# A change to a kernel

A Trainium2 kernel in raw Bass. Each change is traced through the code before it is run; then its result is given, and at the end why.

## The inputs

From the reference program:

~~~python
D_MODEL = 1024
BATCH = 1
SEQ = 1024
DEPTH = 1
DEC_BATCH = 8
DEC_SEQ = 4
PAST_LEN = 4096
PAGE_SIZE = 128
C_CONV = D_MODEL
CONV_WIDTH = 31
N_HEADS = 8
QK_NOPE = 128
QK_ROPE = 64
V_DIM = 128
Q_LORA = 384
KV_LORA = 256
ROPE_THETA = 10000.0
Q_BLOCK = 128
ATTN_SCALE = (QK_NOPE + QK_ROPE) ** -0.5
D_FF = 2816
FFN_CONV_WIDTH = 3
DN_ALPHA = (2.0 * DEPTH) ** 0.25
DN_BETA = (8.0 * DEPTH) ** -0.25
LN_EPS = 1e-5
RMS_EPS = 1e-6
SPLIT_Q = 2 * C_CONV
SPLIT_KV = SPLIT_Q + Q_LORA
SPLIT_KR = SPLIT_KV + KV_LORA
SPLIT_GATE = SPLIT_KR + QK_ROPE
IN_WIDTH = SPLIT_GATE + 2 * D_MODEL
POOL_NUM, POOL_DEN = 5, 4
kernel_name = 'hybrid_conformer_mla_convffn_deepnorm_step'
~~~

The reference program's inputs, by name, type and shape:

~~~text
x_prompt: float32 [1, 1024, 1024]
x_sample: float32 [8, 4, 1024]
cache_kv_latent: float32 [1, 320, 128, 256]
cache_k_rope: float32 [1, 320, 128, 64]
state_conv: float32 [1, 8, 30, 1024]
state_ffn_conv: float32 [1, 8, 2, 5632]
page_table: int32 [8, 32]
w_in: float32 [1, 1024, 4800]
b_in: float32 [1, 4800]
conv_dw_w: float32 [1, 31, 1024]
conv_dw_b: float32 [1, 1024]
conv_ln_g: float32 [1, 1024]
conv_ln_b: float32 [1, 1024]
w_conv_out: float32 [1, 1024, 1024]
q_norm_g: float32 [1, 384]
w_uq: float32 [1, 384, 1536]
kv_norm_g: float32 [1, 256]
w_uk: float32 [1, 256, 8, 128]
w_uv: float32 [1, 256, 8, 128]
w_mla_out: float32 [1, 1024, 1024]
w_mix_out: float32 [1, 1024, 1024]
ln1_g: float32 [1, 1024]
ln1_b: float32 [1, 1024]
w_up: float32 [1, 1024, 5632]
ffn_dw_w: float32 [1, 3, 5632]
ffn_dw_b: float32 [1, 5632]
w_down: float32 [1, 2816, 1024]
ln2_g: float32 [1, 1024]
ln2_b: float32 [1, 1024]
~~~

## The kernel

This version passes the check below. Parts that the changes do not touch are left out, as marked.

~~~python
from contextlib import ExitStack
import numpy as np
import concourse.bass as bass
from concourse import mybir
F32 = mybir.dt.float32
F32R = mybir.dt.float32r
BF16 = mybir.dt.bfloat16
I32 = mybir.dt.int32
ALU = mybir.AluOpType
ACT = mybir.ActivationFunctionType
AX = mybir.AxisListType
P = 128
D = 1024
S = 1024
NB, NT = 8, 4
NS = NB * NT
T = S + NS
CW = 31
FW = 3
H = 8
DN, DR, DV = 128, 64, 128
QL, KL = 384, 256
# ... lines 23 to 30 left out
C_KR = C_KV + KL
C_G = C_KR + DR
NEG = -1.0e30
MT = D // P
CH = T // 3
# ... lines 36 to 39 left out
V_A, V_GL, V_Q, V_KV, V_KR = 0, 8, 16, 19, 21
V_GA, V_GB, V_CB, V_LG, V_LB, V_QG, V_KG, V_FB = 22, 30, 38, 46, 54, 62, 65, 67
# ... lines 42 to 44 left out
def program(nc, A, O):
    ctx = ExitStack()
    with ctx:
        base0 = (nc.sbuf_base + 63) // 64 * 64
        top = nc.sbuf_usable_end
        def at(name, shape, dt, off):
            size = int(np.prod(shape[1:])) * (2 if dt == BF16 else 4)
            assert base0 + off + size <= top, (name, base0 + off + size, top)
            return nc.alloc_sbuf_tensor_at(name, shape, dt, offset=base0 + off)
        def sem(name):
            return ctx.enter_context(nc.semaphore(name))
        ident = at("ident", [P, P], F32, 0)
# ... lines 57 to 64 left out
        RAW, HL = 2, 4
        R0 = 4480
        wraw = at("wraw", [P, RAW, D], F32, R0)
        whi = at("whi", [P, HL, D], F32R, R0 + 8192)
        wlo = at("wlo", [P, HL, D], F32R, R0 + 24576)
# ... lines 70 to 72 left out
        N2 = N1C + MT
# ... lines 74 to 76 left out
        XB = MT * T * 4
# ... lines 78 to 92 left out
        Z = R1 + 4 * XB
# ... lines 94 to 109 left out
        psx = [ctx.enter_context(nc.psum_tensor(f"ps{n}", [P, 3, 512], F32)) for n in "ab"]
        pst = ctx.enter_context(nc.psum_tensor("pst", [P, 2, 512], F32))
# ... lines 112 to 123 left out
        zbuf = at("zbuf", [P, 6, T], F32, X0)
# ... lines 125 to 133 left out
        qnh = at("qnh", [P, 3, T], F32R, Z)
        rq = at("rq", [P, T], F32, Z + 12672)
        qrt2 = at("qrt2", [P, T], F32, X0 + 54912)
        U0 = X0 + 2 * XB
        orow = [at(f"orow{j}", [P, KL + DR], F32, (Z + 25344, Z + 29888)[j]) for j in range(2)]
# ... lines 139 to 142 left out
        qrf = at("qrf", [P, T], F32, X0 + 63360)
        vt = at("vt", [P, H, T], F32, U0)
        pth = at("pth", [P, 8, 2 * P], F32R, U0 + 33792)
# ... lines 146 to 153 stand in the diff
        cnr = at("cnr", [NS, KL], F32, Z + 27136)
        mnew = at("mnew", [H * NT, NB, NS], F32, Z + 28160)
        cnT = at("cnT", [P, 2, NS], F32, Z + 29184)
        krT = at("krT", [P, NS], F32, Z + 29440)
        idx = at("idx", [P, NB, 4], I32, Z + 29568)
        ptb = at("ptb", [P, NB], I32, Z + 29728)
        part = at("part", [P, 4], F32, Z + 29760)
        nmx = at("nmx", [P, 8], F32, Z + 29792)
        rs = at("rs", [P, 8], F32, Z + 29824)
        rr = at("rr", [P, 8], F32, Z + 29856)
        HT = H * NT
        NTL = PAST // P
        cb = [at(f"cb{j}", [P, NTL, KL], F32, X0 + j * 32768) for j in range(2)]
# ... lines 167 to 189 left out
        lfb = at("lfb", [NB, HT], F32, A0 + 52544)
        rfb = at("rfb", [NB, HT], F32, A0 + 52672)
        ffb = at("ffb", [NB, 4, HT], F32, A0 + 52800)
# ... lines 193 to 198 stand in the diff
        ol = at("ol", [P, 2, H, NS], F32, X0 + 65536)
        wuvp = at("wuvp", [P, 2, H * DV], F32, A0 + 16384)
        vth = at("vth", [P, MT, T], F32R, X0)
        vtl = at("vtl", [P, MT, T], F32R, X0 + XB)
        mgh = at("mgh", [P, MT, T], F32R, U0)
# ... lines 204 to 207 left out
        pfx = at("pfx", [P, 2 * FT, NB, FW - 1], F32, Z + 25344)
        x1h = at("x1h", [P, MT, T], F32R, X0 + XB)
        x1l = at("x1l", [P, MT, T], F32R, U0)
# ... lines 211 to 237 left out
        raw_in = [sem(f"w_raw_in{j}") for j in range(RAW)]
        kr_in = sem("w_kr_in")
        hi_done = sem("w_hi_done")
        lo_done = sem("w_lo_done")
        w_used = sem("w_used")
        free = [sem(f"acc_read_{n}") for n in "ab"]
# ... lines 244 to 265 left out
        orow_t = sem("latent_rows_transposed")
        orow_r = sem("latent_rows_read")
        orow_out = [sem(f"latent_rows_out{j}") for j in range(2)]
        hq_in = sem("head_weights_in")
        proj_done = sem("q_projected")
        proj_hi = sem("head_hi_done")
# ... lines 272 to 274 left out
        mx_done = sem("row_max_done")
# ... lines 276 to 281 left out
        o_read = sem("pv_read")
        va_done = sem("first_values_in_psum")
        v_lo = sem("value_lo_done")
        smp_in = sem("sample_tables_in")
# ... lines 286 to 369 left out
        U2 = list(uses)
# ... lines 371 to 400 left out
        def slot3(t, n):
            return t[:, n % t.shape[1], :].rearrange("p (k c) -> p k c", c=P)
# ... lines 403 to 405 left out
        PVB = (0, 1, 1, 0)
        kr_parts = ((0, 64, 0), (64, 32, 32), (96, 32, 0))
# ... lines 408 to 432 left out
        def y_half(t, n, h):
            b = YB[t]
            if b == "A":
# ... lines 436 to 442 left out
            return psx[i % 2][:, i // 2 % 2, 0:CH]
        TURN = [g + (g >= 4) for g in range(8)]
# ... lines 445 to 450 stand in the diff
            def load(n, src):
                sp.wait_ge(lo_done, n + 1)
                sp.dma_start(slot3(wraw, n % RAW), src).then_inc(raw_in[n % RAW], 16)
            for t in range(9):
                if t == 3:
                    load(0, w_in_v[:, :, 0:P])
                if t == 6:
                    load(1, w_in_v[:, :, D:D + P])
                if t >= 4:
                    sp.wait_ge(x_hi, t - 3)
                if t < 8:
                    sp.dma_start(xrow[t % 4][:, :], A["x_prompt"][0, t * P:(t + 1) * P, :]).then_inc(x_in[t % 4], 16)
                else:
                    sp.dma_start(xrow[0][0:NS, :], A["x_sample"].rearrange("b t c -> (b t) c")).then_inc(x_in[0], 16)
                if t == 0:
                    sp.dma_start(ident[:, :], A["c_ident"]).then_inc(c_in, 16)
            row = lambda v: v.rearrange("l (r p) -> (l r) p", p=P)
            rows = [(0, row(A["b_in"][:, 0:C_KR])), (V_GA, row(A["b_in"][:, C_G:])),
# ... lines 469 to 506 left out
            sp.wait_ge(w_used, N1C + HL)
# ... lines 508 to 510 left out
            sp.dma_start(zbuf[:, 0:5, :], z_d[0:5].rearrange("k p n -> p k n")).then_inc(z_in, 16)
            sp.wait_ge(stg_out[1], 16 * (MT + 4))
            sp.dma_start(gab[1][:, :], ga_d[1]).then_inc(ga_in[1], 16)
            sp.dma_start(zbuf[:, 5, :], z_d[5]).then_inc(z_in, 16)
            sp.dma_start(cs[:, :], A["c_rope"]).then_inc(cs_in, 16)
            with sp.Fori(1, MT // 2) as i:
                for t in range(2):
                    sp.wait_ge(lo_done, 2 * i + (N1C + t + 1))
                    sp.dma_start(slot3(wraw, (N1C + t) % RAW), w_co_v[:, :, bass.ds(i * (2 * P) + t * P, P)]
                                 ).then_inc(raw_in[(N1C + t) % RAW], 16)
            uq = A["w_uq"][0].rearrange("(k p) c -> p k c", p=P)
# ... lines 522 to 536 stand in the diff
            wv = lambda name: A[name].rearrange("l (k p) c -> p (l k) c", p=P)
            w_mla_v, w_up_v = wv("w_mla_out"), wv("w_up")
            w_mix_v = wm_d.rearrange("(k p) c -> p k c", p=P)
            w_dn_v = A["w_down"].rearrange("l (k p) c -> p (l k) c", p=P)
            def w_next(n):
                if n < N4:
                    load(n, w_mla_v[:, :, (n - N3) * P:(n - N3 + 1) * P])
                elif n < N5:
# ... lines 545 to 580 left out
            def ffn_load(g, kind):
                n, ns = blk(g, kind)
                sp.wait_ge(lo_done, n + 1)
                if kind in (DOWN0, DOWN1):
                    cols = slice(0, D // 2) if kind == DOWN0 else slice(D // 2, D)
# ... lines 586 to 588 left out
                else:
                    t = kind in (GATE1, VAL1)
                    c = (P if t else 0) + (F if kind in (VAL0, VAL1) else 0)
                    cols = slice(c, c + P) if g == "first" else bass.ds(g[0] * (4 * P) + (c + 2 * P * (1 + g[1])), P)
# ... lines 593 to 622 left out
        def _(act):
# ... lines 624 to 662 left out
            for m in range(MT):
                s = m % 2
                past = lambda t: 1 if m >= CSUM and t % 2 == 0 else 0
                for t in range(4):
# ... lines 667 to 671 left out
                    if t == 0:
# ... lines 673 to 681 left out
                        nc.scalar.activation(split(g_ext[s][:, HALO:]), acc(0), ACT.Identity,
                                             bias=vec[:, m + V_A:m + V_A + 1]).then_inc(free[0], 1)
# ... lines 684 to 687 left out
                    elif t == 1:
                        nc.scalar.activation(split(sg[s][:, :]), acc(1), ACT.Sigmoid,
                                             bias=vec[:, m + V_GL:m + V_GL + 1]).then_inc(free[1], 1)
# ... lines 691 to 731 left out
            def spread(c):
                act.wait_ge(cl_p, CP[f"b{c}"] + 1)
                part = slice(c * CH, (c + 1) * CH)
                nc.scalar.activation(stat[:, part], pst[:, 0, 0:CH], ACT.Copy)
                step(f"br{c}", nc.scalar.activation(s1[:, part], pst[:, 1, 0:CH], ACT.Copy))
            def swish(m):
# ... lines 738 to 740 left out
                step(f"x{m}", nc.scalar.activation(tmp[m % 2][:, :], u[:, m, :], ACT.Silu, scale=vec[:, V_LG + m:V_LG + m + 1],
                                                   bias=vec[:, V_LB + m:V_LB + m + 1]))
# ... lines 743 to 754 left out
            for m in range(MT):
# ... lines 756 to 758 left out
                if m == 5:
# ... lines 760 to 765 left out
                    act.dma_start(O["conv_p"][0, 0], krow[0:HALO, :]).then_inc(krow_out, 16)
                    for b in range(NB):
                        act.dma_start(O["conv_s"][0, b, HALO - NT:, :], krow[HALO + b * NT:HALO + (b + 1) * NT, :]
# ... lines 769 to 777 left out
                    act.dma_start(gab[m % 2][:, :], ga_d[m + 2]).then_inc(ga_in[m % 2], 16)
            def hi_head(h, s):
# ... lines 780 to 791 stand in the diff
                    j = t % 2
# ... lines 793 to 808 stand in the diff
                nc.scalar.activation(sqb[:, k, :], zbuf[:, k if k < 2 else k + 1, :], ACT.Square).then_inc(rms_sq, 1)
            after_ya(1)
            after_ya(2)
            stat_read("skv", 2, rk[:, :], 1.0 / KL, RMS_EPS)
# ... lines 813 to 815 left out
            for k in range(2):
                act.wait_ge(rms_n, k + 1)
                nc.scalar.activation(ckvh[:, k, :], zbuf[:, k, :], ACT.Copy).then_inc(rms_h, 1)
            after_ya(4)
            act.wait_ge(rms_n, 3)
            nc.scalar.activation(kr2[0:DR, :], zbuf[0:DR, 2, :], ACT.Copy).then_inc(rms_h, 1)
# ... lines 822 to 827 stand in the diff
                nc.scalar.activation(qnh[:, k, :], zbuf[:, k + 3, :], ACT.Copy).then_inc(rms_h, 1)
            latent_rows((2, 3))
# ... lines 830 to 841 stand in the diff
                return i if i < 4 else 4 + 2 * (i - 4)
            def act_project(h, s, piece):
                if piece == "rope":
                    act.wait_ge(orow_r, 10)
                    act.wait_ge(qr_t, 3 * h + 3)
                    nc.scalar.activation(qr2[0:DR, :], qrf[0:DR, :], ACT.Copy).then_inc(proj_hi, 1)
                elif piece == "query":
                    act.wait_ge(proj_done, 2 * h + 2)
                    nc.scalar.activation(split(qh[:, :]), acc(1), ACT.Copy, scale=SCALE).then_inc(proj_hi, 1)
                else:
# ... lines 852 to 871 stand in the diff
                    nb = min(4, q + 1 - 4 * g)
                    act.wait_ge(t_done, 12 * h + (cum(q) + g + 4))
                    act.wait_ge(pv_done, 4 * h + (q // 2 + 1))
                    bank = (cum(q) + g) % 2
                    nc.scalar.activation(pth[:, 4 * g:4 * g + nb, (q % 2) * P:(q % 2 + 1) * P],
                                         pst[:, bank, 0:nb * P].rearrange("p (k n) -> p k n", n=P), ACT.Copy
                                         ).then_inc(pt_hi, 1)
            def act_out(h, a_):
# ... lines 880 to 899 stand in the diff
                    act_project(h + 1, 1 - s, "rope")
                    act_project(h + 1, 1 - s, "query")
                act_prob(h, 7)
                if more:
                    act_project(h + 1, 1 - s, "key")
                act_out(h, 3)
            act.sem_inc(o_read, 2)
            for piece in ("rope", "query", "key"):
# ... lines 908 to 916 stand in the diff
            for r in range(4):
                act.wait_ge(ql_t, r + 1)
# ... lines 919 to 926 left out
            def act_exp(b):
                act.wait_ge(mf_done, 3 * b + 3)
                act.wait_ge(spt_done, b + 1)
                nc.scalar.activation(ex[:, 0:1024], pst[:, :, :].rearrange("p r n -> p (r n)"), ACT.Exp,
                                     bias=nmg[:, bass.ds(b, 1)],
                                     accum_out=lsg[:, 0, bass.ds(b, 1)])
                nc.scalar.activation(ex[:, 1024:], sn[:, :], ACT.Exp, bias=nmg[:, bass.ds(b, 1)],
                                     accum_out=lsg[:, 1, bass.ds(b, 1)]).then_inc(ex_done, 1)
# ... lines 935 to 1136 left out
        def _(pool):
# ... lines 1138 to 1198 left out
            for n in range(N1B + 3, N1C):
                lo(n)
            for n in range(N1C, N2):
# ... lines 1202 to 1212 stand in the diff
                if b:
                    pool.wait_ge(ct_done, 8 * (b - 1) + 2 * g + 1)
                pool.indirect_dma_start(kb[:, 8 * g:8 * g + 8, :].rearrange("p t c -> p (t c)"), None, kr_rows,
                                        bass.IndirectOffsetOnAxis(ap=idx[:, b, g:g + 1], axis=0)).then_inc(k_in[g], 16)
            def gather_latent(b, g):
                if b >= 2:
                    pool.wait_ge(spv_done, 2 * (b - 2) + 1 + g // 2)
                pool.indirect_dma_start(cb[b % 2][:, 8 * g:8 * g + 8, :].rearrange("p t c -> p (t c)"), None, kv_rows,
                                        bass.IndirectOffsetOnAxis(ap=idx[:, b, g:g + 1], axis=0)
# ... lines 1222 to 1227 left out
            pool.wait_ge(orow_out[0], 32 * 5)
            pool.wait_ge(orow_out[1], 32 * 4)
# ... lines 1230 to 1288 left out
        def _(dve):
# ... lines 1290 to 1302 left out
            with dve.Fori(0, MT // 2) as i:
                for s in range(2):
# ... lines 1305 to 1325 left out
                    rows = gs_ext[s][:, :, :]
# ... lines 1327 to 1331 left out
                    for k_ in range(CW):
                        for x in range(2):
                            src = g_ext[s][:, k_ + x * 512:k_ + (x + 1) * 512]
# ... lines 1335 to 1342 left out
                        if k_ == 0:
                            after(k)
                            last = link(nc.vector.reduce_sum(um[:, S:], prod[:, :, :, :].rearrange("p b t k -> p (b t) k"),
                                                             axis=AX.X))
# ... lines 1347 to 1445 left out
            def dve_project(h, s, piece):
                if piece == "rope":
                    dve.wait_ge(proj_done, 2 * h + 1)
                    nc.vector.scalar_tensor_tensor(out=split(qrf[0:DR, :]), in0=psx[0][0:DR, :, 0:CH], scalar=SCALE,
                                                   in1=split(cs[0:DR, :]), op0=ALU.mult, op1=ALU.mult).then_inc(qr_t, 1)
                    nc.vector.scalar_tensor_tensor(out=split(qrt[0:DR, :]), in0=psx[0][DR:P, :, 0:CH], scalar=SCALE,
                                                   in1=split(cs[DR:P, :]), op0=ALU.mult, op1=ALU.mult).then_inc(free[0], 1)
                    dve.wait_ge(free[0], 6 * h + (U2[0] + 2))
                    nc.vector.tensor_tensor(qrf[0:DR, :], qrf[0:DR, :], qrt[0:DR, :], ALU.add).then_inc(qr_t, 1)
                    dve.wait_ge(qr_t, 3 * h + 2)
                    for r in (0, DR):
                        last = nc.vector.tensor_copy(qsr[r:r + DR, bass.ds(h, 1), :].rearrange("p o n -> p (o n)"),
# ... lines 1458 to 1488 stand in the diff
                dve.wait_ge(rr_done, 8 * h + (q + 1))
                n = (q + 1) * P
                nc.vector.tensor_scalar(pbuf[q % 3][:, 0:n], pbuf[q % 3][:, 0:n], rr[:, q:q + 1], None,
                                        ALU.mult).then_inc(p_done, 1)
            def dve_prob(h, q):
                for g in range(cum(q + 1) - cum(q)):
                    nb = min(4, q + 1 - 4 * g)
                    dve.wait_ge(pt_hi, 12 * h + (cum(q) + g + 1))
                    cols = slice((q % 2) * P, (q % 2 + 1) * P)
                    nc.vector.tensor_tensor(ptl[:, 4 * g:4 * g + nb, cols],
# ... lines 1499 to 1515 stand in the diff
                dve_prob(h, 6)
                if more:
                    dve_project(h + 1, 1 - s, "rope_lo")
                    dve_project(h + 1, 1 - s, "query")
                dve_prob(h, 7)
                if more:
                    dve_project(h + 1, 1 - s, "key")
            dve.sem_inc(pt_lo, 2)
            dve.wait_ge(orow_r, 10)
            dve.wait_ge(orow_out[0], 32 * 5)
            for piece in ("rope", "rope_lo", "query", "key"):
                dve_project(0, 0, piece)
            dve.wait_ge(smp_in, 16 * 3)
            for g in range(4):
                nc.vector.tensor_scalar(idx[:, :, g], ptb[:, :], 16.0, part[:, g:g + 1],
# ... lines 1531 to 1539 stand in the diff
                                  hbt(qsr[:, :, :].rearrange("p h n -> p (h n)"))).then_inc(ql_c, 1)
            for j in range(2):
                nc.vector.memset(qc[j][DR:P, 2, :], 0.0).then_inc(qc_done, 1)
                nc.vector.memset(qc[j][0:DR, 3, :], 0.0).then_inc(qc_done, 1)
            nc.vector.memset(krT[DR:P, :], 0.0).then_inc(qc_done, 1)
            nc.vector.memset(sn[:, :], NEG).then_inc(qc_done, 1)
            nc.vector.reduce_sum(sel[:, :], ident[:, :].rearrange("p (r q) -> p q r", q=HT), axis=AX.X).then_inc(ql_c, 1)
            dve.wait_ge(ql_p, 1)
            nc.vector.tensor_copy(qlr[:, 1, :], psx[0][:, 1, 0:KL]).then_inc(ql_c, 1)
            dve.wait_ge(ql_p, 2)
            nc.vector.tensor_copy(qall[:, 0, :, :].rearrange("p b (h t) -> p b h t", h=H),
                                  hbt(pst[:, 0, 0:H * NS])).then_inc(ql_c, 1)
            def queries(b, j):
# ... lines 1553 to 1555 left out
                nc.vector.tensor_copy(qc[j][0:DR, 2, :], at_b(qall[0:DR, 2, bass.ds(b, 1), :])).then_inc(qc_done, 1)
# ... lines 1557 to 1671 left out
            def residual(m, cols, c):
                q = ring[f"mix{m}"][0]
                src = acc(q) if c is None else psx[q][:, c, 0:CH]
# ... lines 1675 to 1895 left out
        def _(pe):
# ... lines 1897 to 2026 left out
            wh, wl = slot3(whi, N1B + 3), slot3(wlo, N1B + 3)
# ... lines 2028 to 2034 left out
            last.then_inc(w_used, 1)
            weighed(N1B + 4, "q1", xh, xl)
            pe.wait_ge(cl_s, CS["br2"])
            for m in range(MT):
                last = nc.tensor.transpose(pst[0:KEEP, m // 4, (m % 4) * P:(m % 4 + 1) * P], keep[:, m, :], ident[:, :])
# ... lines 2040 to 2045 left out
            column_sums(ready("skv"), [sqb[:, 0, :]])
            pe.wait_ge(rms_add, 3)
# ... lines 2048 to 2066 stand in the diff
                steps = [(w, x) for wh, wl, xh_, xl_ in pairs for w, x in ((wh, xh_), (wh, xl_), (wl, xh_))]
                for k, (w, x) in enumerate(steps):
                    r = nc.tensor.matmul(out, w, x, start=first and k == 0, stop=last and k == len(steps) - 1)
                return r
            def project(q, wh, wl, k0, c):
                cols = slice(c * CH, (c + 1) * CH)
                return mm3(psx[q][:, c, 0:CH], [(wh[:, k0 + k, :], wl[:, k0 + k, :], qnh[:, k, cols], qnl[:, k, cols])
                                                for k in range(3)])
            def pe_rope(h, s):
                wh, wl = slot3(whi, N2 + 2 * s), slot3(wlo, N2 + 2 * s)
                pe.wait_ge(lo_done, 2 * h + (N2 + RAW + 1))
                pe.wait_ge(free[0], 6 * h + (U2[0] + 1))
# ... lines 2079 to 2081 left out
            def pe_query(h, s, prev=None):
                wh, wl = slot3(whi, N2 + 2 * s), slot3(wlo, N2 + 2 * s)
                pe.wait_ge(free[1], 5 * h + (U2[1] + 1))
                for c in range(3):
                    if c == 2 and prev is not None:
                        pe.wait_ge(o_read, 4 * prev + 5)
                    last = project(1, wh, wl, 0, c)
                last.then_inc(proj_done, 1)
            def pe_key(h, s):
                wh, wl = slot3(whi, N2 + 2 * s), slot3(wlo, N2 + 2 * s)
                pe.wait_ge(free[0], 6 * h + (U2[0] + 2))
                for c in range(2):
# ... lines 2094 to 2110 stand in the diff
                if i == 0:
# ... lines 2112 to 2124 stand in the diff
                                                start=False, stop=True)
                last.then_inc(s_done, 1)
            def pe_prob(h, q):
                pe.wait_ge(p_done, 8 * h + (q + 1))
                for g in range(cum(q + 1) - cum(q)):
                    pe.wait_ge(pt_lo, 12 * h + (cum(q) + g + 1))
                    for k in range(4 * g, min(4 * g + 4, q + 1)):
# ... lines 2132 to 2183 stand in the diff
                if r >= 2:
                    pe.wait_ge(ql_r, r - 1)
                for v in range(4):
                    h, k = 2 * r + v // 2, v % 2
                    last = nc.tensor.transpose(pst[:, r % 2, v * P:(v + 1) * P], wukp[:, k, h * DN:(h + 1) * DN], ident[:, :])
                last.then_inc(ql_t, 1)
            pe.wait_ge(ql_r, 4)
            pe.wait_ge(free[0], U2[0] + 6 * H + 1)
            pe.wait_ge(free[1], U2[1] + 5 * H + 1)
            pe.wait_ge(o_read, 4 * H + 2)
# ... lines 2194 to 2523 left out
    part = 4 * a + np.arange(4)[None, :]
# ... lines 2525 to 2542 left out
~~~

## The check

Each version is built for the chip and then run in the instruction-level simulator with its race detector on. The run must end, and the outputs must be finite and agree with the reference within bounds. A version can fail by a data race, a semaphore race, a deadlock, NaN or inf, wrong values, a read of memory that it has not written, or a refusal by the build. The simulator fills memory that was never written with NaN and refuses most reads of bytes that still belong to an earlier tile. The race detector takes semaphore waits and drains, with what follows from them, as order. Queue order serves between TensorE's matmuls and transposes, except in the row-tile case below; on another engine it does not order a compute instruction's write after an earlier compute instruction's read, whatever the distance. It also counts as data races, when nothing orders them, two engines on one PSUM bank and 32-partition quadrant, reads included; two matmuls from different row tiles of one tiling mode into one bank and quadrant; and two Pool instructions in which different Q7 cores both read or both write the same 16 partitions, the cores being counted from each operand's start partition. A wait on an engine's compute instruction covers its earlier compute instructions. Most reads of SBUF or PSUM bytes last written under another tensor's name are refused, padding included.

## Change 1, to the kernel above

~~~diff
--- before.py
+++ after.py
@@ -146,8 +146,8 @@
         ptl = at("ptl", [P, 8, 2 * P], F32R, U0 + 41984)
         knh = at("knh", [P, S], F32R, U0 + 50176)
         knl = at("knl", [P, S], F32R, U0 + 54272)
-        vh = at("vh", [P, 8, P], F32R, U0 + 58368)
-        vl = at("vl", [P, 8, P], F32R, U0 + 62464)
+        vh = at("vh", [P, 8, 2, P], F32R, U0 + 58368)
+        vl = [x[:, (N2 + 3) % HL, :].rearrange("p (k n) -> p k n", n=P) for x in (whi, wlo)]
         pbuf = [at(f"pbuf{j}", [P, S], F32, (Z + 16896, Z + 20992, Z + 12672)[j]) for j in range(3)]
         qsn = at("qsn", [P, H, NS], F32, Z + 25088)
         qsr = at("qsr", [P, H, NS], F32, Z + 26112)
@@ -193,6 +193,7 @@
         qall = at("qall", [P, 3, NB, HT], F32, A0 + 55552)
         pn = at("pn", [NS, HT], F32, Z + 31904)
         sel = at("sel", [P, HT], F32, Z + 32032)
+        kr8 = at("kr8", [NS, DR], F32, Z + 31904)
         assert N3 % HL == 2
         wukp = at("wukp", [P, 2, H * DN], F32, X0 + 25344)
         wukT = at("wukT", [P, H, 2, P], F32, A0 + 16384)
@@ -445,6 +446,16 @@
         A_CHUNK, A_PAIR, A_ALL = (1, 3, 4, 5, 6, 8, 9, 11), {0: 2, 2: 7, 3: 10}, 11
         V_CHUNK, V_PAIR, V_ALL = (1, 2, 3, 5, 6, 7, 8, 9), {1: 4}, 9
         W = psx[1][:, 2, :]
+        def key_parts(i):
+            n = (i + 1) * P
+            return [(0, n)] if n <= 512 else [(0, n // 2), (n // 2, n)] if i == 4 else [(0, 512), (512, n)]
+        def score_block(i):
+            n = (i + 1) * P
+            if i == 4:
+                return psx[i % 2][:, 0:2, 0:n // 2]
+            return psx[i % 2][:, :, :].rearrange("p b n -> p (b n)")[:, 0:n]
+        def prob_block(i, x):
+            return x.rearrange("p (b n) -> p b n", b=2) if i == 4 else x
         block = ctx.enter_context(nc.Block())
         @block.sync
         def _(sp):
@@ -522,15 +533,19 @@
             uk = A["w_uk"][0].rearrange("(k p) h n -> p k (h n)", p=P)
             uv = A["w_uv"][0].rearrange("(k p) h n -> p k (h n)", p=P)
             HQ = DN + DR
-            with sp.Fori(0, H) as h:
-                sp.wait_ge(lo_done, 2 * h + (N2 + 1))
-                s0, s1_ = slot3(wraw, N2), slot3(wraw, N2 + 1)
-                sp.dma_start(s0[:, 0:3, :], uq[:, :, bass.ds(h * HQ, DN)]).then_inc(raw_in[0], 16)
-                for c, w, f in kr_parts:
-                    sp.dma_start(s0[:, 3:6, c:c + w], uq[:, :, bass.ds(h * HQ + (DN + f), w)]).then_inc(hq_in, 16)
-                sp.dma_start(s0[:, 6:8, :], uk[:, :, bass.ds(h * DN, DN)]).then_inc(hq_in, 16)
-                sp.wait_ge(lo_done, 2 * h + (N2 + 2))
-                sp.dma_start(s1_[:, 0:2, :], uv[:, :, bass.ds(h * DV, DV)]).then_inc(raw_in[1], 16)
+            with sp.Fori(0, H // 2) as i:
+                for s in range(2):
+                    h = 2 * i + s
+                    sp.wait_ge(lo_done, 2 * h + (N2 + 1))
+                    s0, s1_ = slot3(wraw, N2), wraw[:, (N2 + 1) % RAW, 0:4 * P].rearrange("p (k n) -> p k n", k=2)
+                    sp.dma_start(s0[:, 0:3, :], uq[:, :, bass.ds(2 * i * HQ + s * HQ, DN)]).then_inc(raw_in[0], 16)
+                    for c, w, f in kr_parts:
+                        sp.dma_start(s0[:, 3:6, c:c + w], uq[:, :, bass.ds(2 * i * HQ + (s * HQ + DN + f), w)]).then_inc(hq_in, 16)
+                    sp.dma_start(s0[:, 6:8, :], uk[:, :, bass.ds(2 * i * DN + s * DN, DN)]).then_inc(hq_in, 16)
+                    if s == 0:
+                        sp.wait_ge(lo_done, 2 * h + (N2 + 2))
+                        for k in range(2):
+                            sp.dma_start(s1_[:, k, :], uv[:, k, bass.ds(2 * i * DV, 2 * DV)]).then_inc(raw_in[1], 16)
             q, n = ring["ya7"]
             sp.wait_ge(free[q], n + 2)
             sp.dma_start(wukp[:, :, :], uk).then_inc(wuk_in, 16)
@@ -780,12 +795,11 @@
                 act.wait_ge(raw_in[0], 16 * h + 16 * (N2 // RAW + 1))
                 act.wait_ge(hq_in, 64 * h + 64)
                 act.wait_ge(w_used, 2 * h + (N2 + 1))
-                nc.scalar.activation(whi[:, (N2 + 2 * s) % HL, :], wraw[:, 0, :], ACT.Copy).then_inc(hi_done, 1)
-            def hi_head_v(h, s):
-                act.wait_ge(raw_in[1], 16 * h + 16 * (N2 // RAW + 1))
+                nc.scalar.activation(whi[:, (N2 + 2 * s) % HL, :], wraw[:, 0, :], ACT.Copy).then_inc(hi_done, 1 + s)
+            def hi_head_v(h):
+                act.wait_ge(raw_in[1], 16 * h + 16 * (N2 // RAW + 2))
                 act.wait_ge(w_used, 2 * h + (N2 + 2))
-                nc.scalar.activation(whi[:, (N2 + 1 + 2 * s) % HL, 0:2 * P], wraw[:, 1, 0:2 * P], ACT.Copy
-                                     ).then_inc(hi_done, 1)
+                nc.scalar.activation(whi[:, (N2 + 1) % HL, 0:4 * P], wraw[:, 1, 0:4 * P], ACT.Copy).then_inc(hi_done, 1)
             def latent_rows(ts):
                 for t in ts:
                     n = P if t < 8 else NS
@@ -793,16 +807,19 @@
                     act.wait_ge(orow_t, t + 1)
                     if t >= 2:
                         act.wait_ge(orow_out[j], 32 * (t // 2))
-                    if t == 8:
-                        nc.scalar.activation(cnr[:, :], pst[0:n, j, 0:KL], ACT.Copy)
                     nc.scalar.activation(orow[j][0:n, :], pst[0:n, j, 0:KL + DR], ACT.Copy).then_inc(orow_r, 1)
                     act.wait_ge(orow_r, t + 1)
-                    if t < 8:
-                        dc, dk = O["ckv_p"][0, 0, t * P:(t + 1) * P, :], O["kr_p"][0, 0, t * P:(t + 1) * P, :]
-                    else:
-                        dc, dk = (O[x][0].rearrange("b t c -> (b t) c") for x in ("ckv_s", "kr_s"))
+                    dc, dk = O["ckv_p"][0, 0, t * P:(t + 1) * P, :], O["kr_p"][0, 0, t * P:(t + 1) * P, :]
                     act.dma_start(dc, orow[j][0:n, 0:KL]).then_inc(orow_out[j], 16)
                     act.dma_start(dk, orow[j][0:n, KL:]).then_inc(orow_out[j], 16)
+            def latent_rows_of_samples():
+                for k in range(2):
+                    nc.scalar.activation(cnr[:, k * P:(k + 1) * P], pst[0:NS, k, 320:320 + P], ACT.Copy)
+                nc.scalar.activation(kr8[:, :], pst[0:NS, 0, 448:448 + DR], ACT.Copy).then_inc(orow_r, 1)
+                act.wait_ge(orow_r, 9)
+                dc, dk = (O[x][0].rearrange("b t c -> (b t) c") for x in ("ckv_s", "kr_s"))
+                act.dma_start(dc, cnr[:, :]).then_inc(orow_out[0], 16)
+                act.dma_start(dk, kr8[:, :]).then_inc(orow_out[0], 16)
             after_ya(0)
             act.wait_ge(z_in, 32)
             for k in range(5):
@@ -822,6 +839,9 @@
             nc.scalar.activation(kr2[DR:P, :], zbuf[0:DR, 2, :], ACT.Copy).then_inc(rms_h, 1)
             act.wait_ge(krow_out, 16 * (NB + 1))
             latent_rows((0, 1))
+            act.dma_start(mnew[:, :, :], A["c_new"]).then_inc(smp_in, 16)
+            act.dma_start(part[:, :], A["c_part"]).then_inc(smp_in, 16)
+            act.dma_start(ptb[:, :], A["page_table"]).then_inc(smp_in, 16)
             after_ya(5)
             for k in range(3):
                 act.wait_ge(rms_n, k + 4)
@@ -830,12 +850,10 @@
             after_ya(6)
             latent_rows((4, 5))
             hi_head(0, 0)
-            hi_head_v(0, 0)
+            hi_head_v(0)
             after_ya(7)
-            act.dma_start(mnew[:, :, :], A["c_new"]).then_inc(smp_in, 16)
-            act.dma_start(part[:, :], A["c_part"]).then_inc(smp_in, 16)
-            act.dma_start(ptb[:, :], A["page_table"]).then_inc(smp_in, 16)
-            latent_rows((6, 7, 8))
+            latent_rows((6, 7))
+            latent_rows_of_samples()
             nc.scalar.activation(cnT[:, :, :], zbuf[:, 0:2, S:], ACT.Copy)
             nc.scalar.activation(krT[0:DR, :], zbuf[0:DR, 2, S:], ACT.Copy).then_inc(orow_r, 1)
             def cum(i):
@@ -852,20 +870,19 @@
                     act.wait_ge(w_used, 2 * h + (N2 + HL + 1))
                     nc.scalar.activation(knh[:, :].rearrange("p (b n) -> p b n", b=2), psx[0][:, 0:2, :], ACT.Copy
                                          ).then_inc(proj_hi, 1)
-            def act_values(h, half):
+            def act_values(h, i2, r):
                 act.wait_ge(pv_done, 4 * h + 1)
-                if half:
+                if r < 3:
+                    act.wait_ge(va_done, 3 * i2 + (r + 1))
+                else:
                     act.wait_ge(w_used, 2 * h + (N2 + HL + 2))
-                else:
-                    act.wait_ge(va_done, h + 1)
-                nc.scalar.activation(vh[:, 4 * half:4 * half + 4, :].rearrange("p k n -> p (k n)"), psx[half][:, 2, :], ACT.Copy
+                nc.scalar.activation(vh[:, 2 * r:2 * r + 2, :, :].rearrange("p k e n -> p (k e n)"), psx[r % 2][:, 2, :], ACT.Copy
                                      ).then_inc(proj_hi, 1)
             def act_exp_row(h, i):
                 act.wait_ge(mx_done, 8 * h + (i + 1))
                 act.wait_ge(t_done, 12 * h + (cum(i - 2) + 3 if i >= 3 else (1, 3, 1)[i]))
                 n = (i + 1) * P
-                src = psx[i % 2][:, :, :].rearrange("p b n -> p (b n)")[:, 0:n]
-                nc.scalar.activation(pbuf[i % 3][:, 0:n], src, ACT.Exp, bias=nmx[:, i:i + 1],
+                nc.scalar.activation(prob_block(i, pbuf[i % 3][:, 0:n]), score_block(i), ACT.Exp, bias=nmx[:, i:i + 1],
                                      accum_out=rs[:, i:i + 1]).then_inc(free[i % 2], 1)
             def act_prob(h, q):
                 for g in range(cum(q + 1) - cum(q)):
@@ -880,20 +897,19 @@
                 act.wait_ge(pv_done, 4 * h + (a_ + 2))
                 nc.scalar.activation(vt[:, bass.ds(h, 1), a_ * 2 * P:(a_ + 1) * 2 * P].rearrange("p o n -> p (o n)"),
                                      psx[PVB[a_]][:, 2, 0:2 * P], ACT.Copy).then_inc(o_read, 1)
-            def act_head(h, s, more):
+            def act_head(h, s, more, i2):
                 for i in range(8):
                     act_exp_row(h, i)
-                    if i in (1, 2):
-                        if i == 2:
-                            act_prob(h, 0)
-                        act_values(h, i - 1)
-                    if i >= 3:
+                    if i >= 2:
                         act_prob(h, i - 2)
+                    if i <= 3 and s == 0:
+                        act_values(h, i2, i)
                     if i in (4, 6):
                         act_out(h, i // 2 - 2)
-                    if i == 2 and more:
+                    if i == 3 and more:
                         hi_head(h + 1, 1 - s)
-                        hi_head_v(h + 1, 1 - s)
+                        if s:
+                            hi_head_v(h + 1)
                 act_out(h, 2)
                 act_prob(h, 6)
                 if more:
@@ -908,9 +924,9 @@
                 act_project(0, 0, piece)
             with act.Fori(0, H // 2 - 1) as i:
                 for s in range(2):
-                    act_head(2 * i + s, s, True)
-            act_head(H - 2, 0, True)
-            act_head(H - 1, 1, False)
+                    act_head(2 * i + s, s, True, i)
+            act_head(H - 2, 0, True, H // 2 - 1)
+            act_head(H - 1, 1, False, H // 2 - 1)
             act.wait_ge(pv_done, 4 * H + 1)
             hi(N3)
             hi(N3 + 1)
@@ -1202,11 +1218,13 @@
                 lo(n)
             with pool.Fori(0, H // 2) as i:
                 for s in range(2):
-                    for v, w in ((0, D), (1, 2 * P)):
+                    for v, w in ((0, D), (1, 4 * P)):
+                        if s and v:
+                            continue
                         n = N2 + 2 * s + v
                         pool.wait_ge(hi_done, 4 * i + (n + 1))
                         nc.gpsimd.tensor_tensor(wlo[:, n % HL, 0:w], wraw[:, v, 0:w],
-                                                whi[:, n % HL, 0:w].bitcast(F32), ALU.subtract).then_inc(lo_done, 1)
+                                                whi[:, n % HL, 0:w].bitcast(F32), ALU.subtract).then_inc(lo_done, 1 + s)
             kv_rows = A["cache_kv_latent"].rearrange("l g (a r) c -> (l g a) (r c)", r=8)
             kr_rows = A["cache_k_rope"].rearrange("l g (a r) c -> (l g a) (r c)", r=8)
             def gather_rope(b, g):
@@ -1458,31 +1476,33 @@
                                                      qrf[0:DR, S:])
                     last.then_inc(qr_t, 1)
                 elif piece == "rope_lo":
-                    dve.wait_ge(proj_hi, 5 * h + 1)
+                    dve.wait_ge(proj_hi, 5 * h + 2 * s + 1)
                     nc.vector.tensor_tensor(qr2[DR:P, :], qrf[0:DR, :], qr2[0:DR, :].bitcast(F32), ALU.subtract
                                             ).then_inc(qr_lo, 1)
                 elif piece == "query":
-                    dve.wait_ge(proj_hi, 5 * h + 2)
+                    dve.wait_ge(proj_hi, 5 * h + 2 * s + 2)
                     nc.vector.tensor_scalar(qsn[:, bass.ds(h, 1), :].rearrange("p o n -> p (o n)"), psx[1][:, 2, CH - NS:CH],
                                             SCALE, None, ALU.mult)
                     nc.vector.scalar_tensor_tensor(out=split(ql[:, :]), in0=acc(1), scalar=SCALE,
                                                    in1=split(qh[:, :].bitcast(F32)), op0=ALU.mult, op1=ALU.subtract
                                                    ).then_inc(free[1], 1)
                 else:
-                    dve.wait_ge(proj_hi, 5 * h + 3)
+                    dve.wait_ge(proj_hi, 5 * h + 2 * s + 3)
                     nc.vector.tensor_tensor(knl[:, :].rearrange("p (b n) -> p b n", b=2), psx[0][:, 0:2, :],
                                             knh[:, :].bitcast(F32).rearrange("p (b n) -> p b n", b=2), ALU.subtract
                                             ).then_inc(free[0], 1)
-            def dve_values(h, half):
-                dve.wait_ge(proj_hi, 5 * h + (4 + half))
-                rows = slice(4 * half, 4 * half + 4)
-                nc.vector.tensor_tensor(vl[:, rows, :].rearrange("p k n -> p (k n)"), psx[half][:, 2, :],
-                                        vh[:, rows, :].bitcast(F32).rearrange("p k n -> p (k n)"), ALU.subtract
-                                        ).then_inc(v_lo, 1)
+            def dve_values(h, r):
+                dve.wait_ge(proj_hi, 5 * h + (4 + r))
+                rows = slice(2 * r, 2 * r + 2)
+                for e in range(2):
+                    last = nc.vector.tensor_tensor(vl[e][:, rows, :],
+                                                   psx[r % 2][:, 2, :].rearrange("p (k e n) -> p e k n", k=2, e=2)[:, e, :, :],
+                                                   vh[:, rows, e, :].bitcast(F32), ALU.subtract)
+                last.then_inc(v_lo, 1)
             def dve_max(h, i):
                 dve.wait_ge(s_done, 8 * h + (i + 1))
-                src = psx[i % 2][:, :, :].rearrange("p b n -> p (b n)")[:, 0:(i + 1) * P]
-                nc.vector.reduce_max(nmx[:, i:i + 1], src, axis=AX.X, negate=True).then_inc(mx_done, 1)
+                nc.vector.reduce_max(nmx[:, i:i + 1], score_block(i), axis=AX.XY if i == 4 else AX.X, negate=True
+                                     ).then_inc(mx_done, 1)
             def dve_scale(h, q):
                 dve.wait_ge(free[q % 2], 5 * h + (U2[1] + 3 + q // 2) if q % 2 else 6 * h + (U2[0] + 4 + q // 2))
                 nc.vector.reciprocal(rr[:, q:q + 1], rs[:, q:q + 1]).then_inc(rr_done, 1)
@@ -1499,17 +1519,15 @@
                                             pst[:, (cum(q) + g) % 2, 0:nb * P].rearrange("p (k n) -> p k n", n=P),
                                             pth[:, 4 * g:4 * g + nb, cols].bitcast(F32), ALU.subtract
                                             ).then_inc(pt_lo, 1)
-            def dve_head(h, s, more):
+            def dve_head(h, s, more, i2):
                 for i in range(8):
                     dve_max(h, i)
                     if i:
                         dve_scale(h, i - 1)
-                    if i == 1:
-                        dve_values(h, 0)
+                    if 1 <= i <= 4 and s == 0:
+                        dve_values(h, i - 1)
                     if i >= 2:
                         dve_prob(h, i - 2)
-                    if i == 2:
-                        dve_values(h, 1)
                 dve_scale(h, 7)
                 if more:
                     dve_project(h + 1, 1 - s, "rope")
@@ -1531,9 +1549,9 @@
                                         ALU.mult, ALU.add).then_inc(idx_done, 1)
             with dve.Fori(0, H // 2 - 1) as i:
                 for s in range(2):
-                    dve_head(2 * i + s, s, True)
-            dve_head(H - 2, 0, True)
-            dve_head(H - 1, 1, False)
+                    dve_head(2 * i + s, s, True, i)
+            dve_head(H - 2, 0, True, H // 2 - 1)
+            dve_head(H - 1, 1, False, H // 2 - 1)
             dve.wait_ge(pv_done, 4 * H + 1)
             hbt = lambda x: x.rearrange("p (h b t) -> p b h t", h=H, b=NB)
             nc.vector.tensor_copy(qall[:, 2, :, :].rearrange("p b (h t) -> p b h t", h=H),
@@ -2048,19 +2066,22 @@
             column_sums(ready("sq"), [sqb[:, 2, :]])
             def latent_rows(ts):
                 for t in ts:
-                    n = P if t < 8 else NS
-                    j = t % 2
+                    cols, j = slice(t * P, (t + 1) * P), t % 2
                     if t >= 2:
                         pe.wait_ge(orow_r, t - 1)
                     for k in range(2):
-                        nc.tensor.transpose(pst[0:n, j, k * P:(k + 1) * P], zbuf[:, k, t * P:t * P + n], ident[:, :])
-                    nc.tensor.transpose(pst[0:n, j, KL:KL + DR], zbuf[0:DR, 2, t * P:t * P + n], ident[0:DR, 0:DR]
-                                        ).then_inc(orow_t, 1)
+                        nc.tensor.transpose(pst[:, j, k * P:(k + 1) * P], zbuf[:, k, cols], ident[:, :])
+                    last = nc.tensor.transpose(pst[:, j, KL:KL + DR], zbuf[0:DR, 2, cols], ident[0:DR, 0:DR])
+                    if t >= 6:
+                        last = nc.tensor.transpose(pst[0:NS, j, 320:320 + P], zbuf[:, j, S:], ident[:, :])
+                    if t == 6:
+                        last = nc.tensor.transpose(pst[0:NS, j, 448:448 + DR], zbuf[0:DR, 2, S:], ident[0:DR, 0:DR])
+                    last.then_inc(orow_t, 1)
             for m in range(3, MT):
                 weighed(N1C + m, f"ya{m}", sh, sl)
                 if m >= 4:
                     pe.wait_ge(rms_n, 3)
-                    latent_rows(((0, 1), (2, 3), (4, 5), (6, 7, 8))[m - 4])
+                    latent_rows(((0, 1), (2, 3), (4, 5), (6, 7))[m - 4])
             def cum(i):
                 return i if i < 4 else 4 + 2 * (i - 4)
             def mm3(out, pairs, first=True, last=True):
@@ -2094,17 +2115,21 @@
                     cols = slice(c * 512, (c + 1) * 512)
                     last = mm3(psx[0][:, c, :], [(wh[:, 6 + k, :], wl[:, 6 + k, :], ckvh[:, k, cols], ckvl[:, k, cols])
                                                  for k in range(2)])
-                last.then_inc(w_used, 1)
-            def pe_values(h, s, half):
-                wh, wl = slot3(whi, N2 + 1 + 2 * s), slot3(wlo, N2 + 1 + 2 * s)
-                if not half:
+                last.then_inc(w_used, 1 + s)
+            def pe_values(h, i2, r):
+                wh, wl = (x[:, (N2 + 1) % HL, 0:4 * P].rearrange("p (k n) -> p k n", k=2) for x in (whi, wlo))
+                if r == 0:
                     pe.wait_ge(lo_done, 2 * h + (N2 + RAW + 2))
                     pe.wait_ge(o_read, 4 * h + 2)
-                for t in range(4 * half, 4 * half + 4):
+                elif r == 1:
+                    pe.wait_ge(free[1], 5 * h + (U2[1] + 2))
+                else:
+                    pe.wait_ge(v_lo, 4 * i2 + (r - 1))
+                for t in (2 * r, 2 * r + 1):
                     cols = slice(t * P, (t + 1) * P)
-                    last = mm3(psx[half][:, 2, (t % 4) * P:(t % 4 + 1) * P],
+                    last = mm3(psx[r % 2][:, 2, (t % 2) * 2 * P:(t % 2 + 1) * 2 * P],
                                [(ckvh[:, k, cols], ckvl[:, k, cols], wh[:, k, :], wl[:, k, :]) for k in range(2)])
-                last.then_inc(w_used if half else va_done, 1)
+                last.then_inc(w_used if r == 3 else va_done, 1)
             def pe_scores(h, i):
                 q = i % 2
                 pe.wait_ge(free[q], 5 * h + (U2[1] + 2 + i // 2) if q else 6 * h + (U2[0] + 3 + i // 2))
@@ -2112,13 +2137,12 @@
                     pe.wait_ge(free[1], 5 * h + (U2[1] + 2))
                     pe.wait_ge(qr_lo, h + 1)
                 cols = slice(i * P, (i + 1) * P)
-                for c in range(i // 4 + 1):
-                    n = min(512, (i + 1) * P - c * 512)
-                    ks = slice(c * 512, c * 512 + n)
+                for c, (k0, k1) in enumerate(key_parts(i)):
+                    ks, n = slice(k0, k1), k1 - k0
                     out = psx[q][:, c, 0:n]
                     mm3(out, [(qh[:, cols], ql[:, cols], knh[:, ks], knl[:, ks])], last=False)
                     nc.tensor.matmul(out, qr2[:, cols], kr2[:, ks], start=False, stop=False)
-                    diag = c == i // 4
+                    diag = k1 == (i + 1) * P
                     last = nc.tensor.matmul(out, qr2[:, cols], krl[:, ks], start=False, stop=not diag)
                     if diag:
                         last = nc.tensor.matmul(psx[q][:, c, n - P:n], identb[:, :], maskb[:, :],
@@ -2132,52 +2156,59 @@
                         last = nc.tensor.transpose(pst[:, (cum(q) + g) % 2, (k % 4) * P:(k % 4 + 1) * P],
                                                    pbuf[q % 3][:, k * P:(k + 1) * P], ident[:, :])
                     last.then_inc(t_done, 1)
-            def pe_out(h, a_):
+            def pe_out(h, s, i2, a_):
                 pe.wait_ge(pt_lo, 12 * h + (cum(2 * a_ + 2) + 2))
                 if a_ < 2:
-                    pe.wait_ge(v_lo, 2 * h + 2)
+                    pe.wait_ge(v_lo, 4 * i2 + 4)
+                    pe.wait_ge(o_read, 4 * h + 2)
                 else:
                     pe.wait_ge(o_read, 4 * h + (4 if a_ == 2 else 3))
                 k_last = 2 * a_ + 1
                 for k in range(k_last + 1):
                     c0 = P if k == k_last else 0
-                    last = mm3(psx[PVB[a_]][:, 2, c0:2 * P], [(vh[:, k, :], vl[:, k, :], pth[:, k, c0:],
+                    last = mm3(psx[PVB[a_]][:, 2, c0:2 * P], [(vh[:, k, s, :], vl[s][:, k, :], pth[:, k, c0:],
                                                                ptl[:, k, c0:])], first=k == 0, last=k == k_last)
                 last.then_inc(pv_done, 1)
-            def pe_head(h, s, more):
+            def pe_head(h, s, more, i2, first=False):
                 for i in range(8):
-                    if i == 3:
-                        pe_values(h, s, 1)
+                    if i == 3 and s == 0:
+                        pe_values(h, i2, 2)
                     pe_scores(h, i)
-                    if i == 1:
-                        pe_values(h, s, 0)
+                    if i <= 1 and s == 0 and not first:
+                        pe_values(h, i2, i)
                     if i >= 2:
                         pe_prob(h, i - 2)
+                    if i == 3 and s == 0:
+                        pe_values(h, i2, 3)
                     if i in (4, 6):
-                        pe_out(h, i // 2 - 2)
+                        pe_out(h, s, i2, i // 2 - 2)
                 if more:
                     pe.wait_ge(o_read, 4 * h + 3)
                     pe_rope(h + 1, 1 - s)
-                pe_out(h, 2)
+                pe_out(h, s, i2, 2)
                 pe_prob(h, 6)
                 if more:
                     pe_query(h + 1, 1 - s, h)
                 pe_prob(h, 7)
                 if more:
                     pe_key(h + 1, 1 - s)
-                pe_out(h, 3)
+                pe_out(h, s, i2, 3)
             pe.wait_ge(rms_l, 6)
-            pe.wait_ge(orow_r, 9)
             pe.sem_inc(t_done, 3)
             pe.sem_inc(pv_done, 1)
             pe_rope(0, 0)
             pe_query(0, 0)
             pe_key(0, 0)
-            with pe.Fori(0, H // 2 - 1) as i:
+            pe.wait_ge(orow_r, 9)
+            for r in range(2):
+                pe_values(0, 0, r)
+            for h in range(2):
+                pe_head(h, h, True, 0, first=True)
+            with pe.Fori(1, H // 2 - 1) as i:
                 for s in range(2):
-                    pe_head(2 * i + s, s, True)
-            pe_head(H - 2, 0, True)
-            pe_head(H - 1, 1, False)
+                    pe_head(2 * i + s, s, True, i)
+            pe_head(H - 2, 0, True, H // 2 - 1)
+            pe_head(H - 1, 1, False, H // 2 - 1)
             pe.wait_ge(wuk_in, 16)
             pe.wait_ge(pt_lo, 12 * H + 2)
             for r in range(4):
~~~

### Trace

1. The hunks, in order:
 - `vh` becomes `[P, 8, 2, P]`. `vl` becomes two views of slot `(N2+3)%HL` of `whi` and `wlo`.
 - `kr8` is added at Z+31904, over `pn` and `sel`.
 - `key_parts`, `score_block` and `prob_block` split score row 4 as 320+320.
 - SP loads values per head pair, as two DMAs on `raw_in[1]`.
 - ACT: `hi_done` goes up by 1+s, and `hi_head_v` runs once per pair. The sample rows move to `cnr`/`kr8`, and the sample table DMAs are issued earlier. `act_values` has four rounds.
 - Pool: `lo_done` goes up by 1+s, and there is one value slot per pair.
 - DVE: `proj_hi` waits gain 2s, `dve_values` has four rounds, and row 4 uses an XY maximum.
 - PE: sample transposes go into columns 320:512 of `pst`. `pe_values` has four rounds, two of them ahead of head 0. The `orow_r` wait moves, and `pe_out` gets an `o_read` wait.

2. Space. `vh` is 8·2·128·4 = 8192 bytes, U0+58368 to U0+66560. That is exactly the old `vh` plus `vl`. One `whi` slot holds 1024 elements, so `"p (k n)"` with n=128 gives k=8, as `vl` needs.

3. Is slot N2+3 free? Heads use N2+2s and values use N2+1. The assert gives N3%4=2. With four counts per pair N3=N2+16, so N2%4=2 and `vl` sits in slot 1. Its earlier reader is weight N2-1 (ya7). DVE writes only after `proj_hi` 4, which follows `va_done` 1 from PE, which is past ya7. At the end ACT waits `pv_done >= 4 * H + 1` before `hi(N3)`, which covers every `pe_out`, and Pool's `wlo` write follows that. The name is still `whi`/`wlo`, so no foreign-name read arises.

4. `w_used` after the HL offset. Pair 0: key(0) gives N2+1, values r=3 gives +2, key(1) adds 2 to give +4. Pair 1: +5, +6, +8. `act_project` key for h=1 waits N2+HL+3, which only key(1) can pass. For h=2 it waits +5. `hi_head` for h=3 waits N2+7, that is HL+3, met by key(1)'s jump to +4. `hi_head_v(2)` waits N2+6 = HL+2, the pair's value round. All agree.

5. `hi_done` goes +1, +2, +4 per pair, and Pool waits +1, +2, +3. `lo_done` matches that. SP for h=1 waits N2+3 = RAW+1, for h=2 N2+5 (reached by +4), and for pair 1 values N2+6, that is RAW+4. `pe_rope(1)` waits RAW+3, met by the +4 step. The increment of 2 on an engine instruction is a small legality question: the Trainium skill's overview gives compute increments as 1. DMAs increment through the same call with 16, and no printed line forbids 2. This stays a residual risk.

6. Do two DMAs sharing `raw_in[1]` race? `16 * h + 16 * (N2 // RAW + 2)` at h=0 is base+32, at h=2 base+64, always the full sum of both. The DMA page of the Trainium skill warns about partial sums filling a count; here no partial count is awaited. The next pair's loads follow `lo_done`, after the previous wait. The total is 4·32 = 128 = 16·H, so later constants hold.

7. `proj_hi` is 3 + 4 + 3 = 10 per pair. Head 1 rope waits 5+2+1 = 8, after the 7 of head 0. Head 2 waits 11. `dve_values` r=0..3 waits 4..7. `va_done` is 3 per pair against `3 * i2 + (r + 1)`. `v_lo` is 4 per pair against `4 * i2 + 4`.

8. Bank 2 of `psx`. r=0 writes psx[0] after `o_read` 4h+2 (preset 2, all outs of head h-1), with rope's reads closed by the `free[0]` wait. r=1 writes psx[1] after `free[1]` 5h+U2+2, DVE's query read; DVE had waited for ACT's. r=2 and r=3 wait `v_lo` 4i2+1 and +2, the DVE reads of r=0 and r=1, each after ACT's. `pe_out` a=0 and a=1 wait for `v_lo` 4 plus `o_read` 4h+2, which serves odd heads. Each round holds two 256-column groups in one bank, run one after another, so the second group's clear hits a finished group.

9. Deadlock in head 0? PE: prelude r0, r1; scores 0, 1, 2; prob 0; r2 waits `v_lo` 1. DVE gives that at i=1 after max1 and scale0, needing ACT's round 0, which follows exp0. PE scores 3, prob 1 (`pt_lo` preset 2), then r3 waits `v_lo` 2, from DVE i=2 after max2, with ACT round 1 after exp1. ACT round 2 needs `va_done` 3, issued before scores 3. ACT i=3: exp3, prob 1, round 3 after PE's r3. PE scores 4, prob 2, out 0 waits `v_lo` 4, from DVE i=4 after max4. No cycle. `Fori(1, 3)` covers pairs 1 and 2, and the tail has i2=3. In pair 1, r0 and r1 come after scores 0 and 1, with the same dependencies.

10. `vh` and `vl` reuse: ACT waits `pv_done` 4h+1 at the even head, all outs of the former pair, and DVE follows through `proj_hi`. The index `vh[:, k, s, :]` matches the column order (t, e, n) written by 256-wide moving slices and split by `"p (k e n) -> p e k n"`. DVE has one PSUM and one SBUF input, which is legal.

11. Row 4: parts (0,320) and (320,640); the mask lands at columns 192:320 of bank 1, the last 128 keys. `score_block` is `[P,2,320]` and `prob_block` of 640 is the same shape. Rows 5 to 7 keep 512 plus the rest, flat. The XY reduction and the accumulated sum both cover 640 elements.

12. Sample rows: t=6 puts latent half 0 at 320:448 and rope at 448:512 of bank 0; t=7 puts half 1 in bank 1. ACT reads after `orow_t` 8. No `pst` write comes before PE's `orow_r >= 9`, now after `pe_key`; the projections write only `psx`. `orow_out[0]` reaches 4·32+32 = 160 = 32·5, `orow_out[1]` 128. DVE waits the 160 before it later writes `sel`, so `kr8`'s outgoing DMA is done. Its own read follows `orow_r` 9.

13. The earlier `mnew`, `part`, `ptb` DMAs touch Z+28160..29184 and Z+29728..29776. The neighbours are clear: `orow[0]` ends at Z+26624 and `orow[1]` starts at Z+29888. ACT has waited `krow_out` and `rms_n` 3. Earlier tenants of those bytes are in left-out lines, so this cannot be closed fully, and no printed tensor conflicts.

14. Weighing: all printed counts, banks and views agree. The riskiest new access is `vl` in the weight slot, closed by `act.wait_ge(pv_done, 4 * H + 1)` at the end and the `va_done` chain at the start. What remains is the unseen earlier tenant of step 13 and the increment of 2. The forecast is a pass.

Verdict before the run: it passes the check (chance of passing: 77 in 100).

### Result

The version passed the check.

## Why change 1 passed

A near version deadlocked:

~~~text
DeadlockException: Deadlock detected!
simulate(): machine quiescent with 8 timeline(s) still parked — deadlock:
  Core 0: PE waits for DVE, DVE waits for ACT, ACT waits for PE.
  The program has branches, so an instruction said to be still to come may never run.
  Core 0: PE is stuck at I-8684 (EventSemaphore, just before kernel.py:2090): value_lo_done (Sem169) is 3 and must be >= 4. DVE I-4246 (TensorTensor, kernel.py:1498) adds 1 on each pass of its loop, and DVE is stuck in that loop at I-4300; 7 more instructions would add to it.
[cut]
~~~

From that version to this one:

~~~diff
--- before.py
+++ after.py
@@ -1525,8 +1525,8 @@
                     if i:
                         dve_scale(h, i - 1)
+                    if 1 <= i <= 4 and s == 0:
+                        dve_values(h, i - 1)
                     if i >= 2:
                         dve_prob(h, i - 2)
-                    if 1 <= i <= 4 and s == 0:
-                        dve_values(h, i - 1)
                 dve_scale(h, 7)
                 if more:
~~~

The order of DVE's work in row 4 of an even head is where it could most easily break. PE finishes `pe_prob(h, 2)` and then, in `pe_out` for pair 0, waits `v_lo` 4. That fourth increment is `dve_values(h, 3)`. ACT's `act_prob(h, 2)` waits `pv_done >= 4 * h + (q // 2 + 1)`, which is 2 in head 0. The preset gives 1, so PE's first `pe_out` must finish. DVE's `dve_prob(h, 2)` waits `pt_hi` 3, which only that ACT step supplies.

Here `if 1 <= i <= 4 and s == 0: dve_values(h, i - 1)` stands before `dve_prob(h, i - 2)`. DVE therefore needs only ACT's round 3, which ACT issues at i=3, before `act_prob(h, 2)`. `v_lo` reaches 4, PE's first output runs, and ACT follows.

The near version put `dve_prob` first. Its message gives PE → DVE → ACT → PE with `value_lo_done` at 3, needing 4. That matches pair 0, row 4. The exact DVE and ACT waits are likely the `pt_hi` and `pv_done` ones, since the message as printed does not name them. The rule comes from the code: each engine runs in order, so a producer placed behind a wait that depends on its consumer closes a cycle.

The trace in hindsight. The forecast was right. Step 9 decided it: it placed the fourth `v_lo` increment at "DVE i=4 after max4" and ACT's round 3 at i=3. Step 9 is incomplete: it left out `act_prob(h, 2)`'s wait for `pv_done` 2, the edge that makes DVE's order matter, and step 14 named the `vl` slot as riskiest instead. The result settles step 5's doubt for the build and the simulator: `hi_done`, `lo_done` and `w_used` increments of 2 are accepted. A chip run is not run. Step 13 rested on left-out lines about earlier tenants of those bytes; the pass shows no conflict that the checker saw.

To carry over. When work that feeds a new semaphore wait is inserted into an in-order engine's loop, check which waits stand before it in the same trip, and follow each through the other engines to see whether it needs the very instruction that waits for the new work.
